# A change to a kernel

A Trainium2 kernel in Tile for eight cores. Each change is traced through the code before it is run; then its result is given, and at the end why.

## The inputs

From the reference program:

~~~python
D_MODEL = 1024
BATCH = 1
SEQ = 1024
DEPTH = 1
N_META = 16
CHUNK = 64
GDN_HEADS = 8
GDN_DK = 128
GDN_DV = 128
GDN_CONV = 4
RET_HEADS = 4
RET_DK = 256
RET_DV = 256
D_FF = 2816
FFN_CONV = 3
ROPE_BASE = 10000.0
EPS = 1e-6
GDN_QK = GDN_HEADS * GDN_DK
GDN_V = GDN_HEADS * GDN_DV
RET_QK = RET_HEADS * RET_DK
RET_V = RET_HEADS * RET_DV
IN_WIDTHS = (GDN_QK, GDN_QK, GDN_V, GDN_V, GDN_HEADS, GDN_HEADS,
             RET_QK, RET_QK, RET_V, RET_V, D_MODEL, D_MODEL)
D_IN = sum(IN_WIDTHS)
SPLIT_IDX = tuple(int(i) for i in np.cumsum(IN_WIDTHS)[:-1])
kernel_name = 'hybrid_gdn_retention_convffn_meta'
_drawn_inputs = setup_float32
def setup_float32(seed: int = 0) -> dict:
    key = jax.random.key(0)
    ks = jax.random.split(key, 16)
    f32 = jnp.float32
    nrm = lambda k, shape, s: jax.random.normal(k, shape, f32) * s
    dt = jnp.exp(jax.random.uniform(ks[6], (DEPTH, GDN_HEADS), f32, math.log(1e-3), math.log(1e-1)))
    return {
        'x': nrm(ks[0], (BATCH, SEQ, D_MODEL), 1.0),
        'meta': nrm(ks[1], (N_META, D_MODEL), 1.0),
        'norm1': 1.0 + nrm(ks[2], (DEPTH, D_MODEL), 0.02),
        'w_in': nrm(ks[3], (DEPTH, D_MODEL, D_IN), D_MODEL ** -0.5),
        'gdn_conv_w': nrm(ks[4], (DEPTH, GDN_CONV, 2 * GDN_QK + GDN_V), GDN_CONV ** -0.5),
        'gdn_a_log': jnp.log(jax.random.uniform(ks[5], (DEPTH, GDN_HEADS), f32, 1.0, 16.0)),
        'gdn_dt_bias': dt + jnp.log(-jnp.expm1(-dt)),
        'gdn_norm': 1.0 + nrm(ks[7], (DEPTH, GDN_DV), 0.02),
        'w_out': nrm(ks[8], (DEPTH, D_MODEL, D_MODEL), D_MODEL ** -0.5),
        'norm2': 1.0 + nrm(ks[9], (DEPTH, D_MODEL), 0.02),
        'w_ffn_up': nrm(ks[10], (DEPTH, D_MODEL, 2 * D_FF), D_MODEL ** -0.5),
        'ffn_conv_w': nrm(ks[11], (DEPTH, FFN_CONV, 2 * D_FF), FFN_CONV ** -0.5),
        'ffn_conv_b': nrm(ks[12], (DEPTH, 2 * D_FF), 0.02),
        'w_ffn_down': nrm(ks[13], (DEPTH, D_FF, D_MODEL), D_FF ** -0.5),
        'norm_f': 1.0 + nrm(ks[14], (D_MODEL,), 0.02),
    }
def setup_float32(seed=0):
    import zlib
    import numpy as np
    out = dict(_drawn_inputs(seed))
    spreads = {}
    factors = {'norm1': 3.116, 'gdn_norm': 8.0, 'norm2': 10.973, 'ffn_conv_b': 22.117, 'norm_f': 23.601}
    for name, (base, spread) in spreads.items():
        noise = np.random.default_rng([zlib.crc32(name.encode()), seed]).standard_normal(out[name].shape)
        drawn = base * np.exp(spread * noise) if base else spread * noise
        out[name] = __import__('jax').numpy.asarray(drawn.astype(out[name].dtype))
    for name, factor in factors.items():
        out[name] = (out[name] * factor).astype(out[name].dtype)
    return out
def setup_inputs():
    return {k: jnp.asarray(v).astype(jnp.bfloat16) for k, v in setup_float32(0).items()}
~~~

## The kernel

This version passes the check below. Parts that the changes do not touch are left out, as marked.

~~~python
import ml_dtypes
import numpy as np
import concourse.bass as bass
from concourse import mybir
from concourse.kernels.custom_comms.mesh import (
    tile_mesh_alltoall_device,
)
from concourse.replica_groups import (
    CoreAddress,
    get_dma_mask_from_physical,
    logical_to_physical_core_id,
)
BF = mybir.dt.bfloat16
F32 = mybir.dt.float32
AF = mybir.ActivationFunctionType
AL = mybir.AluOpType
AX = mybir.AxisListType
NPBF = ml_dtypes.bfloat16
NM = 16
L = 1040
HALF = 528
D = 1024
KT = 8
FF = 2816
NFF = 22
EPS = 1e-6
# ... lines 27 to 41 left out
def chunk(n):
    return (0, NM) if n == 0 else (NM + 128 * (n - 1), 128)
def make_tables():
# ... lines 45 to 50 left out
    cb = np.stack([np.asarray(m, np.float32) for m in consts], 1).astype(NPBF)
# ... lines 52 to 54 left out
    rope = np.stack([np.cos(ang), np.sin(ang)], 1).astype(NPBF)
    pc = np.zeros((8, 128, 32), np.float64)
    mini = np.zeros((8, NM, NM), np.float32)
    for core in range(8):
        r, hf = core // 2, core % 2
        lg = np.log(1.0 - 2.0 ** (-5.0 - r))
        for n in range(5):
            c0, cn = chunk(n)
# ... lines 63 to 71 left out
        ss, cc = q[:, None], q[None, :]
        mini[core] = (ss <= cc) if hf == 0 else -1.0 * (ss > cc)
    return cb, rope, pc.astype(np.float32), mini.astype(NPBF)
def kernel(tc, ins, outs):
    nc = tc.nc
    V, S, G, T = nc.vector, nc.scalar, nc.gpsimd, nc.tensor
# ... lines 78 to 80 left out
    rope_d = nc.inline_tensor(rope_np, name="rope_tab")
    pc_d = nc.inline_tensor(pc_np, name="pc_tab")
    mini_d = nc.inline_tensor(mini_np, name="mini_tab")
    pid = nc.partition_id()
    hf = pid % 2
    rh = pid // 2
    q4 = pid // 4
    x2 = ins["x"][0]
    wi = ins["w_in"][0].rearrange("(k p) c -> p k c", p=128)
    from contextlib import ExitStack
    es = ExitStack()
    with es:
        ps = es.enter_context(tc.tile_pool(name="ps", bufs=2, space=bass.MemoryType.PSUM))
        cst = es.enter_context(tc.tile_pool(name="cst", bufs=1))
        big = es.enter_context(tc.tile_pool(name="big", bufs=1))
        mh = cst.tile([128, 5], F32, name="mh")
        V.memset(mh[:], -0.5)
# ... lines 98 to 113 stand in the diff
        mask2 = cb[:, 4:6, :]
        m1 = cb[:, 6:8, :]
        lmask = cb[:, 8:14, :]
        pc = cst.tile([128, 32], F32, name="pc")
        mini = cst.tile([NM, NM], BF, name="mini")
        eps = cst.tile([128, 1], F32, name="eps")
        V.memset(eps[:], EPS)
# ... lines 121 to 124 left out
        nfb = cst.tile([128, 1024], BF, name="nfb")
        colA = cst.tile([128, 28], F32, name="colA")
        n1, n2, cw = colA[:, 0:8], colA[:, 8:16], colA[:, 16:28]
        stB = cst.tile([88, 2, 128], BF, name="stB")
# ... lines 129 to 138 left out
        def load_ff(pool, i, gate=None):
# ... lines 140 to 145 left out
            for h_ in range(2):
                c0 = h_ * FF + i * 256
# ... lines 148 to 153 left out
        with mx:
            m = mx.enter_context(tc.tile_pool(name="mx", bufs=1))
            wk = mx.enter_context(tc.tile_pool(name="wk", bufs=2))
            wk1 = mx.enter_context(tc.tile_pool(name="wk1", bufs=1))
            w2p = mx.enter_context(tc.tile_pool(name="w2p", bufs=5))
            sx = ExitStack()
            xp = sx.enter_context(tc.tile_pool(name="xp", bufs=9))
            xq = sx.enter_context(tc.tile_pool(name="xq", bufs=2))
# ... lines 162 to 165 left out
            def load_x(i):
                t = xp.tile([128, D], BF, name="xt", tag="xt")
                if i == 0:
                    nc.sync.dma_start(out=t[0:NM, :], in_=ins["meta"][:, :])
                else:
                    nc.sync.dma_start(out=t[:], in_=x2[128 * (i - 1):128 * i, :])
                return t
# ... lines 173 to 181 stand in the diff
                pt = pb([128, KT, 128], "pt", "pr")
                for k in range(KT):
                    T.transpose(pt[:, k, 0:cn], xs[0:cn, k * 128:(k + 1) * 128], ident[0:cn, 0:cn])
                V.tensor_tensor(hnT[:, :, c0:c0 + cn], pt[:, :, 0:cn], n1.unsqueeze(2).to_broadcast([128, KT, cn]), AL.mult)
            offs = [0, 1024, 2048, 3072, 8208]
            LD = nc.sync.dma_start
            LD(out=cb[:, 0:1, :], in_=cb_d[:, 0:1, :])
# ... lines 189 to 198 stand in the diff
            LD(out=pc[:], in_=pc_d[bass.ds(pid, 1), :, :].rearrange("a p c -> p (a c)"))
            LD(out=hd8[:, 0, :], in_=ins["gdn_a_log"][0].partition_broadcast(128))
            LD(out=hd8[:, 1, :], in_=ins["gdn_dt_bias"][0].partition_broadcast(128))
            LD(out=wqkv[0], in_=wi[:, :, bass.ds(pid * 128 + offs[0], 128)])
            LD(out=wqkv[1], in_=wi[:, :, bass.ds(pid * 128 + offs[1], 128)])
            LD(out=cb[:, 1:6, :], in_=cb_d[:, 1:6, :])
            LD(out=wqkv[2], in_=wi[:, :, bass.ds(pid * 128 + offs[2], 128)])
            LD(out=gnb[:], in_=ins["gdn_norm"][0].partition_broadcast(128))
            LD(out=mini[:], in_=mini_d[bass.ds(pid, 1), :, :].rearrange("a p c -> p (a c)"))
            LD(out=cb[:, 6:14, :], in_=cb_d[:, 6:14, :])
            psA = pb([128, 16], "psA", "pr")
            T.transpose(psA[:], stA[:], ident[0:16, 0:16])
            V.tensor_copy(colA[:, 0:16], psA[:])
            gz = m.tile([128, 9, 256], BF, name="gz", tag="Tz")
# ... lines 213 to 215 left out
            for n in range(9):
                norm_tile(n, xts[n])
                if n == 2:
                    diag = m.tile([128, 12, 128], BF, name="diag", tag="Td")
                    psC = pb([128, 12], "psC", "pr")
                    T.transpose(psC[:], stC[:], ident[0:12, 0:12])
                    V.tensor_copy(cw, psC[:])
# ... lines 223 to 229 stand in the diff
                last_gate = S.activation(gz[0:cn, n, 128:256], pg[0:cn, 128:256], AF.Tanh, scale=0.5)
                V.tensor_copy(gab[0:cn, n, :, :], pg[0:cn, 256:272].rearrange("p (a b) -> p a b", a=2))
            oh = pc[:, 15:23]
            V.tensor_tensor(gab[:], gab[:], oh.unsqueeze(1).unsqueeze(1).to_broadcast([128, 9, 2, 8]), AL.mult)
            zz = m.tile([128, 9, 2], F32, name="zz")
            V.tensor_reduce(zz[:], gab[:], AX.X, AL.add)
            hsel = m.tile([128, 2, 8], F32, name="hsel")
            V.tensor_tensor(hsel[:], hd8[:], oh.unsqueeze(1).to_broadcast([128, 2, 8]), AL.mult)
            hs = m.tile([128, 2], F32, name="hs")
            V.tensor_reduce(hs[:], hsel[:], AX.X, AL.add)
            z = m.tile([128, 2, 9], F32, name="z")
            V.tensor_scalar(z[:, 0, :], zz[:, :, 0], hs[:, 1:2], None, AL.add)
# ... lines 242 to 247 left out
            tb = table("natural_log_exp_and_others", last_gate)
# ... lines 249 to 252 left out
            sp = m.tile([128, 2, 9], F32, name="sp")
            V.scalar_tensor_tensor(sp[:], z[:], 0.0, az2[:], AL.max, AL.add)
            lgt = m.tile([128, 9], F32, name="lgt")
            V.tensor_scalar(lgt[:], sp[:, 0, :], ea, -1.0, AL.mult, AL.mult)
            V.memset(lgt[0:128, 0:1], 0.0)
            V.tensor_scalar(lgt[0:NM, 0:1], sp[0:NM, 0, 0:1], az[0:NM, 18:19], -1.0, AL.mult, AL.mult)
            lh = m.tile([128, 2, 9], BF, name="lh")
            V.tensor_copy(lh[:, 0, :], lgt[:])
            V.tensor_tensor(lh[:, 1, :], lgt[:], lh[:, 0, :], AL.subtract)
            lhf = m.tile([128, 2, 9], F32, name="lhf")
            V.tensor_copy(lhf[:], lh[:])
            pcol = pf([128, 3, 9], "pcol", "pr")
            for i, lt in enumerate((tri, strl, ones)):
                for e in range(2):
# ... lines 267 to 272 stand in the diff
            for e in range(2):
                for n in range(9):
                    V.tensor_scalar(LT[:, e, n, :], tri, lhf[:, e, n:n + 1], None, AL.mult)
            ga = m.tile([128, 9, 128], BF, name="ga")
            G.tensor_scalar(ga[:], gz[:, :, 128:256], 0.5, 0.5, AL.mult, AL.add)
# ... lines 278 to 355 stand in the diff
            ptx = pb([128, KT, 128], "ptx", "pr")
            pth = pb([128, KT, 2], "pth", "pr")
            for k in range(KT):
                T.transpose(ptx[:, k, :], xr[:, k * 128:(k + 1) * 128], ident)
                T.transpose(pth[:, k, :], xhs[:, k * 128:(k + 1) * 128], ident[0:2, 0:2])
            V.tensor_copy(xT[:, :, 2:130], ptx[:])
# ... lines 362 to 450 stand in the diff
                V.tensor_copy(St[:, n + 1, :], pst[:])
            sendA = m.tile([128, 8, 130], BF, name="sendA", tag="Td")
            sendB = m.tile([128, 8, 2, 130], BF, name="sendB", tag="Tq")
            for grp in GRPS:
                n0, ng = grp[0], len(grp)
# ... lines 456 to 462 stand in the diff
                    if n > 0:
                        T.matmul(po[C, i, :], lhsT=AQ[:, n, 0, :], rhs=St[:, n, :], start=False, stop=True, skip_group_check=True)
                for i, n in enumerate(grp):
                    jk = wk.tile([128, 128], BF, name="jk", tag="jk")
                    S.activation(jk[C, :], po[C, i, :], AF.Square, accum_out=so[C, 0, i:i + 1])
                V.tensor_tensor(so[C, 1, 0:ng], so[C, 0, 0:ng], fq2[C, gs], AL.mult)
# ... lines 469 to 475 stand in the diff
                if n0 > 0:
                    S.copy(sendA[:, n0 - 1:n0 - 1 + ng, 2:130], pty[:, 0:ng, :])
                nh = min(ng, 8 - n0)
                V.tensor_copy(sendA[:, n0:n0 + nh, 0:2], pty[:, 0:nh, cn - 2:cn])
# ... lines 480 to 486 stand in the diff
                return w
            rqk = rr.tile([128, 2, 2, HALF], BF, name="rqk")
            for j, o in enumerate((4112, 5136)):
                w = load_r(o)
                raw = wk1.tile([128, 2, HALF], BF, name="raw", tag="raw", bufs=2)
                for b in range(2):
                    for g0 in (0, 264):
                        pr = pf([128, 512], "pr", "pp")
                        for k in range(KT):
                            T.matmul(pr[:, 0:264], lhsT=w[:, k, b * 128:(b + 1) * 128], rhs=hh(k, g0, 264), start=(k == 0), stop=(k == KT - 1))
                        S.copy(raw[:, b, g0:g0 + 264], pr[:, 0:264])
                t1 = wk1.tile([128, 2, HALF], BF, name="t1", tag="t1", bufs=2)
                t2 = wk1.tile([128, 2, HALF], BF, name="t2", tag="t2")
                V.tensor_tensor(t1[:], raw[:], rope[:, 0, :].unsqueeze(1).to_broadcast([128, 2, HALF]), AL.mult)
                V.tensor_tensor(t2[:], raw[:], rope[:, 1, :].unsqueeze(1).to_broadcast([128, 2, HALF]), AL.mult)
                V.tensor_tensor(rqk[:, j, 0, :], t1[:, 0, :], t2[:, 1, :], AL.subtract)
                V.tensor_tensor(rqk[:, j, 1, :], t1[:, 1, :], t2[:, 0, :], AL.add)
            wv = load_r(6160)
            vp = rr.tile([128, 5, 256], BF, name="vp")
            vf = rr.tile([NM, 256], BF, name="vf")
            for n in range(5):
                c0, cn = chunk(n)
                pr = pf([128, 256], "prv", "pp")
                for k in range(KT):
                    T.matmul(pr[0:cn, :], lhsT=hh(k, c0, cn), rhs=wv[:, k, :], start=(k == 0), stop=(k == KT - 1))
                S.mul(vp[0:cn, n, :], pr[0:cn, :], pc[0:cn, n:n + 1])
            V.tensor_scalar(vf[:], vp[0:NM, 0, :], pc[0:NM, 25:26], None, AL.mult)
# ... lines 514 to 520 stand in the diff
            scT = rr.tile([128, 5, 128], BF, name="scT")
# ... lines 522 to 533 stand in the diff
                vv = vf[:] if n == 0 else vp[:, n, :]
                for b in range(2):
                    T.matmul(psr[:, b * 256:(b + 1) * 256], lhsT=kr[C, n, b * 128:(b + 1) * 128], rhs=vv, start=(n == 0 and b == 0), stop=(n == 4 and b == 1), skip_group_check=True)
                S.copy(Sr[:, n, :], psr[:])
            sall = big.tile([128, 512], BF, name="sall")
            V.memset(sall[:], 0.0)
            with tc.collective(replica_groups=GROUPS, shared_outs=[sall[:]], sems=1, stream="state") as cc:
                for arm in tc.SwitchCoreId([mybir.EngineType.Pool], n=256):
                    me = arm.logical % 8
                    if me % 2 == 0:
                        pa, mask = peer(arm, me + 1)
                        cc.remote_dma(sall[:], Sr[:, 4, :], remote_sem=cc.sems[0], pid=pa.pnc, routing_id=pa.rid, dma_engine_mask=mask)
# ... lines 546 to 549 left out
            V.tensor_scalar(spr[:], sall[:], pc[:, 23:24], None, AL.mult)
            osb = rr.tile([128, 5, 256], F32, name="osb")
            sor = rr.tile([128, 3, 5], F32, name="sor")
            V.memset(sor[:, 0, :], 0.0)
            for grp in ([0], [1, 2], [3, 4]):
# ... lines 555 to 561 stand in the diff
                    T.matmul(po, lhsT=scT[C, n, C], rhs=vp[C, n, :], start=(i == 0), stop=False, skip_group_check=True)
                    if n > 0:
                        for b in range(2):
                            T.matmul(po, lhsT=rqk[:, 0, b, c0:c0 + cn], rhs=Sr[:, n - 1, b * 256:(b + 1) * 256], start=False, stop=False, skip_group_check=True)
                    for b in range(2):
                        T.matmul(po, lhsT=rqk[:, 0, b, c0:c0 + cn], rhs=spr[:, b * 256:(b + 1) * 256], start=False, stop=(b == 1), skip_group_check=True)
                S.copy(osb[C, n0:n0 + ng, :], por[C, 0:ng, :])
                for i, n in enumerate(grp):
                    jk = wk.tile([128, 256], BF, name="jkr", tag="jkr")
                    S.activation(jk[C, :], osb[C, n, :], AF.Square, accum_out=sor[C, 0, n:n + 1])
            V.tensor_tensor(sor[:, 1, :], sor[:, 0, :], pc[:, 10:15], AL.mult)
            G.tensor_scalar(sor[:, 2, :], sor[:, 1, :], EPS, 1.0, AL.add, AL.mult)
            G.tensor_tensor(sor[:, 2, :], sor[:, 2, :], mh[:, 0:5], AL.pow)
            V.tensor_tensor(sor[:, 2, :], sor[:, 2, :], pc[:, 5:10], AL.mult)
            wgr = load_r(7184)
            wgb = load_r(9232)
            for grp in ([0, 1, 2], [3, 4]):
                pty = pb([128, 3, 2, 128], "ptyb", "pr")
                for i, n in enumerate(grp):
# ... lines 581 to 587 stand in the diff
                    S.activation(gr[C, 0:256], prg[C, 0, :], AF.Silu)
                    S.activation(gr[C, 256:512], prg[C, 1, :], AF.Tanh, scale=0.5)
                    V.scalar_tensor_tensor(gr[C, 0:256], gr[C, 256:512], 1.0, gr[C, 0:256], AL.add, AL.mult)
                    yb = wk.tile([128, 256], BF, name="yb", tag="W")
                    V.scalar_tensor_tensor(yb[C, :], osb[C, n, :], sor[C, 2, n:n + 1], gr[C, 0:256], AL.mult, AL.mult)
                    for b in range(2):
                        T.transpose(pty[:, i, b, C], yb[C, b * 128:(b + 1) * 128], ident[C, C])
                for hh_ in range(2):
                    d0 = 4 * hh_
                    if grp[0] == 0:
                        (S.copy if hh_ else V.tensor_copy)(sendB[:, d0:d0 + 2, :, 2:130], pty[:, 1:3, :, :])
                        V.tensor_copy(sendB[:, d0, :, 0:2], pty[:, 0, :, NM - 2:NM])
                        V.tensor_copy(sendB[:, d0 + 1:d0 + 3, :, 0:2], pty[:, 1:3, :, 126:128])
                    else:
                        last_send = (S.copy if hh_ else V.tensor_copy)(sendB[:, d0 + 2:d0 + 4, :, 2:130], pty[:, 0:2, :, :])
                        V.tensor_copy(sendB[:, d0 + 3, :, 0:2], pty[:, 0, :, 126:128])
            wo = big.tile([128, KT, D], BF, name="wo", tag="H")
            for k in range(KT):
                nc.sync.dma_start(out=wo[:, k, :], in_=ins["w_out"][0].rearrange("(k p) c -> p k c", p=128)[:, k, :])
# ... lines 607 to 615 stand in the diff
            V.tensor_copy(fcol[:].rearrange("p a b -> p (a b)"), pfc[:].rearrange("p a b -> p (a b)"))
            tile_mesh_alltoall_device(tc, recvA[:], sendA[:], "R p S f -> S p R f", replica_groups=GROUPS)
            tile_mesh_alltoall_device(tc, recvB[:], sendB[:].rearrange("p a b c -> p a (b c)"), "R p S f -> S p R f", replica_groups=GROUPS)
        fx = es.enter_context(tc.tile_pool(name="fx", bufs=1, reuse_waits="tile"))
        fw = es.enter_context(tc.tile_pool(name="fw", bufs=3, reuse_waits="tile"))
        yT = fx.tile([128, KT, 130], BF, name="yT")
        V.tensor_tensor(yT[:].rearrange("p (r e) c -> p r e c", e=2), recvA[:].rearrange("p (r e) c -> p r e c", e=2), recvB[:].rearrange("p (r h) f -> p r h f", h=2)[:, :, bass.ds(q4, 1), :].rearrange("p r a (e c) -> p r (a e) c", e=2), AL.add)
        for i in range(NPRE, NPAIR):
            load_ff(fx, i, recvB[0:1, 0, 0:1])
        warm = pf([128, 512], "warm")
        for i in range(16):
            T.matmul(warm[:], lhsT=ident, rhs=sendB[:].rearrange("p a b c -> p (a b c)")[:, 0:512], start=True, stop=True)
# ... lines 628 to 631 left out
        for b0, bn in ((0, 3), (3, 3), (6, 2)):
            pw = pf([128, 3, 130], "pwo", "pp")
# ... lines 634 to 643 left out
        tb = table("natural_log_exp_and_others", last_send)
        order(S.activation(rst[:], pss2[:], AF.Ln, bias=eps[:], scale=1.0 / D), tb)
        rsb = fx.tile([128, 130], F32, name="rsb")
        table("silu_and_others", S.activation(rsb[:], rst[:], AF.Exp, scale=-0.5))
        V.tensor_tensor(h2n[:], h2[:], n2.unsqueeze(2).to_broadcast([128, KT, 130]), AL.mult)
        for k in range(0, KT, 2):
            V.tensor_tensor(hn2[:, k:k + 2, :], h2n[:, k:k + 2, :], rsb[:].unsqueeze(1).to_broadcast([128, 2, 130]), AL.mult)
        pd0 = pf([128, 512], "pd0", "pr")
        pd1 = pf([128, 512], "pd1", "pr")
        pdn = (pd0, pd1)
        for k in range(KT):
            T.matmul(pdn[k // 4][:, (k % 4) * 128:(k % 4 + 1) * 128], lhsT=h2[:, k, 2:130], rhs=ident, start=(k % 4 == 0), stop=False, skip_group_check=True)
        for i in range(NFF):
# ... lines 657 to 663 stand in the diff
                S.activation(t[:], pu[:, 2:130], AF.Identity, bias=fcol[:, 3, blk:blk + 1], scale=fcol[:, 2, blk:blk + 1])
                V.scalar_tensor_tensor(t[:], pu[:, 1:129], fcol[:, 1, blk:blk + 1], t[:], AL.mult, AL.add)
                o_ = fw.tile([128, 128], BF, name="fo", tag=f"fo{h_}")
                V.scalar_tensor_tensor(o_[:], pu[:, 0:128], fcol[:, 0, blk:blk + 1], t[:], AL.mult, AL.add)
                uv.append(o_)
            sa = fw.tile([128, 128], BF, name="sa", tag="sa")
            S.activation(sa[:], uv[0][:], AF.Silu)
            gg = fw.tile([128, 128], BF, name="gg", tag="gg")
            G.tensor_tensor(gg[:], sa[:], uv[1][:], AL.mult)
            for c in range(2):
                T.matmul(pdn[c][:], lhsT=gg[:], rhs=ffw[i][1][:, c * 512:(c + 1) * 512], start=False, stop=(i == NFF - 1), skip_group_check=True)
# ... lines 675 to 689 left out
        with tc.collective(replica_groups=GROUPS, shared_outs=[allo[:]], sems=2, stream="final") as cc:
            for arm in tc.SwitchCoreId([mybir.EngineType.Pool], n=256):
                me = arm.logical % 8
                if me > 0:
                    pa, mask = peer(arm, 0)
                    for c in range(2):
                        cc.remote_dma(allo[:, c, me, :], fin[:, c * 512:(c + 1) * 512], remote_sem=cc.sems[c], pid=pa.pnc, routing_id=pa.rid, dma_engine_mask=mask)
# ... lines 697 to 702 left out
~~~

## The check

Each version is built for the chip and then run in the instruction-level simulator with its race detector on. The run must end, and the outputs must be finite and agree with the reference within bounds. A version can fail by a data race, a semaphore race, a deadlock, NaN or inf, wrong values, a read of memory that it has not written, or a refusal by the build. The simulator fills memory that was never written with NaN and refuses most reads of bytes that still belong to an earlier tile. Tile gives a tile its slot at its first write; tiles of one tag take their slots in the order in which the code first writes them, while other ready work may be reordered; a deadlock over slots is found when the kernel is built. The race detector takes semaphore waits and drains, with what follows from them, as order. Queue order serves between TensorE's matmuls and transposes, except in the row-tile case below; on another engine it does not order a compute instruction's write after an earlier compute instruction's read, whatever the distance. It also counts as data races, when nothing orders them, two engines on one PSUM bank and 32-partition quadrant, reads included; two matmuls from different row tiles of one tiling mode into one bank and quadrant; and two Pool instructions in which different Q7 cores both read or both write the same 16 partitions, the cores being counted from each operand's start partition. A wait on an engine's compute instruction covers its earlier compute instructions. Most reads of SBUF or PSUM bytes last written under another tensor's name are refused, padding included.

## Change 1, to the kernel above

~~~diff
--- before.py
+++ after.py
@@ -98,16 +98,16 @@
         def rsqrt_eps(o, i_):
             G.tensor_scalar(o, i_, EPS, 1.0, AL.add, AL.mult)
             G.tensor_tensor(o, o, mh[0:o.shape[0], 0:o.shape[1]], AL.pow)
-        NB = {"pp": 2, "pc": 4, "pr": 2}
+        NB = {"pp": 2, "ca": 2, "cb": 2, "pr": 2}
         def table(name, after):
             p = S.preload_act_table_set(name)
             order(p, after)
             return p
         def order(later, earlier):
             tc.add_manual_dep(later.ins, earlier.ins.name, mybir.DependencyInfo(mybir.DependencyClass.NoSync, mybir.DependencyReason.DATA), reason="table order")
-        def pf(shape, nm, tag="pc"):
+        def pf(shape, nm, tag="ca"):
             return ps.tile(shape, F32, name=nm, tag=tag, bufs=NB[tag])
-        def pb(shape, nm, tag="pc"):
+        def pb(shape, nm, tag="ca"):
             return ps.tile(shape, BF, name=nm, tag=tag, bufs=NB[tag])
         cb = cst.tile([128, 14, 128], BF, name="cb")
         ident, tri, strl, ones = (cb[:, i, :] for i in range(4))
@@ -173,9 +173,9 @@
             def norm_tile(i, t):
                 c0, cn = chunk(i)
                 sq = xp.tile([128, D], BF, name="sq", tag="sq", bufs=1)
-                ms = xq.tile([128, 1], F32, name="ms", tag="ms")
+                ms = xq.tile([128, 1], F32, name="ms", tag="ms", bufs=4)
                 S.activation(sq[0:cn, :], t[0:cn, :], AF.Square, scale=1.0 / 32.0, accum_out=ms[0:cn, :])
-                rs = xq.tile([128, 1], F32, name="rs", tag="rs")
+                rs = xq.tile([128, 1], F32, name="rs", tag="rs", bufs=4)
                 rsqrt_eps(rs[0:cn, :], ms[0:cn, :])
                 xs = xq.tile([128, D], BF, name="xs", tag="xs")
                 V.tensor_scalar(xs[0:cn, :], t[0:cn, :], rs[0:cn, :], None, AL.mult)
@@ -189,10 +189,10 @@
             xts = [load_x(0), load_x(1)]
             LD(out=stA[0:8, :], in_=ins["norm1"][0].rearrange("(k p) -> k p", p=128))
             LD(out=stA[8:16, :], in_=ins["norm2"][0].rearrange("(k p) -> k p", p=128))
-            xts += [load_x(2), load_x(3)]
             for j, o in enumerate(offs[3:5]):
                 LD(out=wgt[:, :, j * 128:(j + 1) * 128], in_=wi[:, :, bass.ds(pid * 128 + o, 128)])
             LD(out=wgt[:, :, 256:272], in_=wi[:, :, 4096:4112])
+            xts += [load_x(2), load_x(3)]
             for j in range(3):
                 LD(out=stC[4 * j:4 * j + 4, :], in_=ins["gdn_conv_w"][0][:, bass.ds(pid * 128 + 1024 * j, 128)])
             xts += [load_x(i) for i in range(4, 9)]
@@ -223,7 +223,7 @@
                     for j in range(12):
                         V.tensor_scalar(diag[:, j, :], ident, cw[:, j:j + 1], None, AL.mult)
                 c0, cn = chunk(n)
-                pg = pf([128, 512], "pg", "pc")
+                pg = pf([128, 512], "pg", "ca" if n % 2 else "cb")
                 for k in range(KT):
                     T.matmul(pg[0:cn, 0:272], lhsT=hnT[:, k, c0:c0 + cn], rhs=wgt[:, k, :], start=(k == 0), stop=(k == KT - 1))
                 S.activation(gz[0:cn, n, 0:128], pg[0:cn, 0:128], AF.Silu)
@@ -267,6 +267,8 @@
                     T.matmul(pcol[:, i, :], lhsT=lt, rhs=lh[:, e, :], start=(i == 0 and e == 0), stop=(e == 1), skip_group_check=True)
             ecol = m.tile([128, 3, 9], F32, name="ecol")
             S.activation(ecol[:], pcol[:], AF.Exp)
+            beta = m.tile([128, 9], F32, name="beta")
+            exps = [S.activation(beta[:], sp[:, 1, :], AF.Exp, scale=-1.0)]
             neg = m.tile([128, 9], F32, name="neg")
             V.tensor_scalar(neg[:], ecol[:, 0, :], -1.0, None, AL.mult)
             LT = m.tile([128, 2, 9, 128], BF, name="LT", tag="T4")
@@ -278,78 +280,80 @@
             G.tensor_tensor(ga[:], ga[:], gz[:, :, 0:128], AL.mult)
             G.tensor_tensor(ga[:], ga[:], gnb[:].unsqueeze(1).to_broadcast([128, 9, 128]), AL.mult)
             PA = m.tile([128, 9, 3, 128], BF, name="PA")
+            V.memset(PA[:, 0, :, :], 0.0)
             UL = m.tile([128, 9, 128], BF, name="UL")
-            YX = m.tile([128, 9, 2, 128], BF, name="YX")
+            Yt = m.tile([128, 9, 128], BF, name="Yt")
+            Xt = m.tile([128, 9, 128], BF, name="Xt")
             Zt = m.tile([128, 9, 2, 128], BF, name="Zt", tag="Tz")
             AQa = m.tile([128, 9, 2, 128], BF, name="AQa")
-            St = m.tile([128, 9, 128], BF, name="St", tag="Te")
-            GRPS = ([0], [1, 2, 3, 4], [5, 6, 7, 8])
-            E2s = []
+            E2 = m.tile([128, 9, 2, 128], BF, name="E2", tag="TE2")
             er = m.tile([128, 9, 128], BF, name="er", tag="Te")
-            for grp in GRPS:
+            for grp in ([0], [1, 2, 3, 4], [5, 6, 7, 8]):
                 n0, ng = grp[0], len(grp)
                 cn = chunk(n0)[1]
                 C = slice(0, cn)
                 gs = slice(n0, n0 + ng)
-                c0 = chunk(n0)[0]
-                pd = pf([128, 4, 128], "pd")
+                pd = pf([128, 4, 128], "pd", "ca")
                 for e in range(2):
                     T.matmul(pd[C, 0:ng, C], lhsT=strl[:, C], rhs=LT[:, e, gs, C], start=(e == 0), stop=(e == 1))
                 E = wk.tile([128, 4, 128], BF, name="E", tag="E")
-                S.activation(E[C, 0:ng, C], pd[C, 0:ng, C], AF.Exp)
-                pe = pf([128, 4, 128], "pe")
+                exps.append(S.activation(E[C, 0:ng, C], pd[C, 0:ng, C], AF.Exp))
+                pe = pf([128, 4, 128], "pe", "cb")
                 for e in range(2):
                     T.matmul(pe[:, 0:ng, C], lhsT=ones, rhs=LT[:, e, gs, C], start=(e == 0), stop=(e == 1))
-                S.activation(er[:, gs, C], pe[:, 0:ng, C], AF.Exp)
-                for n in grp:
-                    V.tensor_scalar(AQa[:, n, 1, :], ident, ecol[:, 2, n:n + 1], None, AL.mult)
-                E2 = wk1.tile([128, 4, 2, 128], BF, name="E2", tag="E2", bufs=3)
-                V.tensor_tensor(E2[C, 0:ng, :, C], E[C, 0:ng, C].unsqueeze(2).to_broadcast([cn, ng, 2, cn]), mask2[C, :, C].unsqueeze(1).to_broadcast([cn, ng, 2, cn]), AL.mult)
-                E2s.append(E2)
+                exps.append(S.activation(er[:, gs, C], pe[:, 0:ng, C], AF.Exp))
+                V.tensor_tensor(E2[C, gs, :, C], E[C, 0:ng, C].unsqueeze(2).to_broadcast([cn, ng, 2, cn]), mask2[C, :, C].unsqueeze(1).to_broadcast([cn, ng, 2, cn]), AL.mult)
+            tb = table("silu_and_others", exps[0])
+            for e_ in exps[1:]:
+                order(tb, e_)
             u = m.tile([128, 3, 3 + L], BF, name="u", tag="T1")
             V.memset(u[:, :, 0:3], 0.0)
             qkv = m.tile([128, 3, L], BF, name="qkv", tag="Tq")
+            ss = m.tile([128, 2, 9], F32, name="ss")
+            rn = m.tile([128, 2, 9], F32, name="rn")
+            fq = m.tile([128, 9], F32, name="fq")
+            fq2 = m.tile([128, 9], F32, name="fq2")
+            nk = m.tile([128, 9], F32, name="nk")
+            sc = m.tile([128, 9], F32, name="sc")
+            kds = m.tile([128, 9], F32, name="kds")
             GR = [(0, 400), (400, 384), (784, 256)]
-            for gi, (g0, gn) in enumerate(GR):
+            TG = ([0, 1, 2, 3], [4, 5, 6], [7, 8])
+            CT = ("ca", "cb", "ca")
+            for (g0, gn), grp in zip(GR, TG):
+                n0, ng = grp[0], len(grp)
+                gs = slice(n0, n0 + ng)
                 for j in range(3):
                     pq = pf([128, 512], "pq", "pp")
                     for k in range(KT):
                         T.matmul(pq[:, 0:gn], lhsT=wqkv[j][:, k, :], rhs=hnT[:, k, g0:g0 + gn], start=(k == 0), stop=(k == KT - 1))
                     (V.tensor_copy if j != 1 else S.copy)(u[:, j, 3 + g0:3 + g0 + gn], pq[:, 0:gn])
-                for j in range(3):
-                    pcv = pf([128, 512], "pcv", "pp")
+                for j in (1, 0, 2):
+                    pcv = pf([128, 512], "pcv", "pr")
                     for a in range(4):
                         T.matmul(pcv[:, 0:gn], lhsT=diag[:, 4 * j + a, :], rhs=u[:, j, g0 + a:g0 + a + gn], start=(a == 0), stop=(a == 3))
-                    last_silu = S.activation(qkv[:, j, g0:g0 + gn], pcv[:, 0:gn], AF.Silu)
-            sqk = m.tile([128, 2, L], BF, name="sqk", tag="T3")
-            V.tensor_tensor(sqk[:], qkv[:, 0:2, :], qkv[:, 0:2, :], AL.mult)
-            pss = pf([128, 2, 9], "pss", "pr")
-            V.memset(pss[:], 1.0)
-            for n in range(9):
-                c0, cn = chunk(n)
-                for j in range(2):
-                    T.matmul(pss[0:cn, j, n:n + 1], lhsT=sqk[:, j, c0:c0 + cn], rhs=ones[:, 0:1], start=True, stop=True, skip_group_check=True)
-            lqk = m.tile([128, 2, 9], F32, name="lqk")
-            tb = table("natural_log_exp_and_others", last_silu)
-            order(S.activation(lqk[:], pss[:], AF.Ln, bias=eps[:]), tb)
-            fq = m.tile([128, 9], F32, name="fq")
-            S.activation(fq[:], lqk[:, 0, :], AF.Exp, scale=-0.5)
-            V.tensor_scalar(fq[:], fq[:], 128.0 ** -0.5, None, AL.mult)
-            fq2 = m.tile([128, 9], F32, name="fq2")
-            V.scalar_tensor_tensor(fq2[:], fq[:], 1.0 / 128.0, fq[:], AL.mult, AL.mult)
-            nk = m.tile([128, 9], F32, name="nk")
-            S.activation(nk[:], lqk[:, 1, :], AF.Exp, scale=0.5)
-            sc = m.tile([128, 9], F32, name="sc")
-            V.tensor_tensor(sc[:], lqk[:, 1, :], sp[:, 1, :], AL.add)
-            S.activation(sc[:], sc[:], AF.Exp, scale=-1.0)
-            kds = m.tile([128, 9], F32, name="kds")
-            V.tensor_tensor(kds[:], sc[:], ecol[:, 1, :], AL.mult)
+                    order(S.activation(qkv[:, j, g0:g0 + gn], pcv[:, 0:gn], AF.Silu), tb)
+                sqk = wk1.tile([128, 2, 400], BF, name="sqk", tag="raw", bufs=2)
+                V.tensor_tensor(sqk[:, :, 0:gn], qkv[:, 0:2, g0:g0 + gn], qkv[:, 0:2, g0:g0 + gn], AL.mult)
+                pss = pf([128, 2, 4], "pss", "pr")
+                V.memset(pss[:], 1.0)
+                for i, n in enumerate(grp):
+                    c0, cn = chunk(n)
+                    for j in range(2):
+                        T.matmul(pss[0:cn, j, i:i + 1], lhsT=sqk[:, j, c0 - g0:c0 - g0 + cn], rhs=ones[:, 0:1], start=True, stop=True, skip_group_check=True)
+                V.tensor_scalar(ss[:, :, gs], pss[:, :, 0:ng], EPS, None, AL.add)
+                G.tensor_tensor(rn[:, :, gs], ss[:, :, gs], mh[:, 0:1].unsqueeze(1).to_broadcast([128, 2, ng]), AL.pow)
+                V.tensor_tensor(sc[:, gs], rn[:, 1, gs], rn[:, 1, gs], AL.mult)
+                V.tensor_tensor(sc[:, gs], sc[:, gs], beta[:, gs], AL.mult)
+                V.tensor_tensor(nk[:, gs], rn[:, 1, gs], ss[:, 1, gs], AL.mult)
+                V.tensor_tensor(kds[:, gs], sc[:, gs], ecol[:, 1, gs], AL.mult)
+                V.tensor_scalar(fq[:, gs], rn[:, 0, gs], 128.0 ** -0.5, None, AL.mult)
+                V.scalar_tensor_tensor(fq2[:, gs], fq[:, gs], 1.0 / 128.0, fq[:, gs], AL.mult, AL.mult)
             xr = xp.tile([128, D], BF, name="xr", tag="xt")
             nc.sync.dma_start(out=xr[:], in_=x2[bass.ds(pid * 128, 128), :])
             xh0 = xp.tile([2, D], BF, name="xh0", tag="xt")
             xh1 = xp.tile([2, D], BF, name="xh1", tag="xt")
-            nc.scalar.dma_start(out=xh0[:], in_=ins["meta"][14:16, :])
-            nc.scalar.dma_start(out=xh1[:], in_=x2.rearrange("(j t) d -> j t d", t=128)[bass.ds((pid + 7) % 8, 1), 126:128, :].rearrange("a t d -> (a t) d"))
+            nc.sync.dma_start(out=xh0[:], in_=ins["meta"][14:16, :])
+            nc.sync.dma_start(out=xh1[:], in_=x2.rearrange("(j t) d -> j t d", t=128)[bass.ds((pid + 7) % 8, 1), 126:128, :].rearrange("a t d -> (a t) d"))
             xhs = xp.tile([2, D], BF, name="xhs", tag="xt")
             V.tensor_tensor(xhs[:], xh0[:], xh1[:], AL.subtract)
             V.scalar_tensor_tensor(xhs[:], xhs[:], pc[0:2, 24:25], xh1[:], AL.mult, AL.add)
@@ -362,89 +366,86 @@
             V.tensor_copy(xT[:, :, 0:2], pth[:])
             sx.close()
             rr = mx.enter_context(tc.tile_pool(name="rr", bufs=1, reuse_waits="tile"))
-            for grp in GRPS:
+            Rr = m.tile([128, 9, 2, 128], BF, name="Rr")
+            AQ = m.tile([128, 9, 2, 128], BF, name="AQ", tag="T4")
+            St = m.tile([128, 9, 128], BF, name="St", tag="Te2")
+            for gi, grp in enumerate(TG):
+                ct = CT[gi]
                 n0, ng = grp[0], len(grp)
-                c0, cn = chunk(n0)
                 gs = slice(n0, n0 + ng)
-                V.tensor_tensor(AQa[:, gs, 0, 0:cn], qkv[:, 0, c0:c0 + cn * ng].rearrange("p (n c) -> p n c", n=ng), er[:, gs, 0:cn], AL.mult)
-            Rr = m.tile([128, 9, 2, 128], BF, name="Rr", tag="T3")
-            AQ = m.tile([128, 9, 2, 128], BF, name="AQ", tag="T4")
-            for grp, E2 in zip(GRPS, E2s):
-                n0, ng = grp[0], len(grp)
-                cn = chunk(n0)[1]
-                C = slice(0, cn)
-                gs = slice(n0, n0 + ng)
-                c0 = chunk(n0)[0]
-                ptk = pb([128, 4, 2, 128], "ptk")
+                for p0 in range(n0, n0 + ng, 2):
+                    pk = pf([128, 2, 2, 128], "pk", ct)
+                    for i, n in enumerate(range(p0, min(p0 + 2, n0 + ng))):
+                        a0, cn = chunk(n)
+                        C = slice(0, cn)
+                        T.matmul(pk[C, i, 0, C], lhsT=qkv[:, 1, a0:a0 + cn], rhs=qkv[:, 1, a0:a0 + cn], start=(i == 0), stop=False, skip_group_check=True)
+                        T.matmul(pk[C, i, 1, C], lhsT=qkv[:, 1, a0:a0 + cn], rhs=qkv[:, 0, a0:a0 + cn], start=False, stop=True, skip_group_check=True)
+                        V.scalar_tensor_tensor(PA[C, n, 0:2, C], pk[C, i, :, C], sc[C, n:n + 1], E2[C, n, :, C], AL.mult, AL.mult)
+                ptu = pb([128, 4, 128], "ptu", ct)
                 for i, n in enumerate(grp):
-                    a0 = chunk(n)[0]
+                    T.transpose(ptu[:, i, :], PA[:, n, 0, :], ident)
+                S.copy(UL[:, gs, :], ptu[:, 0:ng, :])
+                idb = ident.unsqueeze(1).to_broadcast([128, ng, 128])
+                V.tensor_tensor(Yt[:, gs, :], PA[:, gs, 0, :], m1[:, 0, :].unsqueeze(1).to_broadcast([128, ng, 128]), AL.mult)
+                V.tensor_tensor(Yt[:, gs, :], idb, Yt[:, gs, :], AL.subtract)
+                V.tensor_tensor(Xt[:, gs, :], UL[:, gs, :], m1[:, 1, :].unsqueeze(1).to_broadcast([128, ng, 128]), AL.mult)
+                V.tensor_tensor(Xt[:, gs, :], idb, Xt[:, gs, :], AL.subtract)
+                for lv in range(6):
+                    b = 2 << lv
+                    def cols(t, par):
+                        return t.rearrange("p n (g two b) -> p n g two b", two=2, b=b)[:, :, :, par, :]
+                    def colv(t, par):
+                        return t.rearrange("p (g two b) -> p g two b", two=2, b=b)[:, :, par, :]
+                    Lm = wk1.tile([128, 4, 128], BF, name="Lm", tag="Lm", bufs=4)
+                    G.tensor_tensor(Lm[:, 0:ng, :], UL[:, gs, :], lmask[:, lv, :].unsqueeze(1).to_broadcast([128, ng, 128]), AL.mult)
+                    pw = pf([128, 4, 128], "pw", ct)
+                    for i, n in enumerate(grp):
+                        T.matmul(pw[:, i, :], lhsT=Lm[:, i, :], rhs=Yt[:, n, :], start=(i == 0), stop=True, skip_group_check=True)
+                    W = wk.tile([128, 4, 128], BF, name="W", tag="W", bufs=3)
+                    S.copy(W[:, 0:ng, :], pw[:, 0:ng, :])
+                    pz = pf([128, 2, 4, 64], "pz", ct)
+                    for i, n in enumerate(grp):
+                        T.matmul(pz[:, 0, i, :], lhsT=Xt[:, n, :], rhs=colv(W[:, i, :], 1), start=(i == 0), stop=True, skip_group_check=True)
+                    for i, n in enumerate(grp):
+                        if lv < 5:
+                            T.matmul(pz[:, 1, i, :], lhsT=W[:, i, :], rhs=colv(Xt[:, n, :], 0), start=False, stop=True, skip_group_check=True)
+                    for j, t in enumerate((Yt, Xt)):
+                        if j == 0 or lv < 5:
+                            yv = cols(t[:, gs, :], 1 - j)
+                            V.tensor_tensor(yv, yv, pz[:, j, 0:ng, :].rearrange("p n (g b) -> p n g b", b=b), AL.subtract)
+            for gi, grp in enumerate(TG):
+                (g0, gn) = GR[gi]
+                for n in grp:
+                    a0, cn = chunk(n)
+                    C = slice(0, cn)
+                    V.tensor_tensor(AQa[:, n, 0, C], qkv[:, 0, a0:a0 + cn], er[:, n, C], AL.mult)
+                    V.tensor_scalar(AQa[:, n, 1, :], ident, ecol[:, 2, n:n + 1], None, AL.mult)
+                    ptk = pb([128, 2, 128], "ptk", "pr")
                     for j in range(2):
-                        T.transpose(ptk[C, i, j, :], qkv[:, 1 + j, a0:a0 + cn], ident)
-                for i, n in enumerate(grp):
-                    S.mul(Rr[C, n, 0, :], ptk[C, i, 1, :], nk[C, n:n + 1])
-                    V.tensor_scalar(Rr[C, n, 1, :], ptk[C, i, 0, :], neg[C, n:n + 1], None, AL.mult)
-                    S.mul(PA[C, n, 2, :], ptk[C, i, 0, :], kds[C, n:n + 1])
-                for i, n in enumerate(grp):
-                    a0 = chunk(n)[0]
-                    pk = pf([128, 2, 128], "pk")
-                    T.matmul(pk[C, 0, C], lhsT=qkv[:, 1, a0:a0 + cn], rhs=qkv[:, 1, a0:a0 + cn], start=True, stop=False, skip_group_check=True)
-                    T.matmul(pk[C, 1, C], lhsT=qkv[:, 1, a0:a0 + cn], rhs=qkv[:, 0, a0:a0 + cn], start=False, stop=True, skip_group_check=True)
-                    V.scalar_tensor_tensor(PA[C, n, 0:2, C], pk[C, :, C], sc[C, n:n + 1], E2[C, i, :, C], AL.mult, AL.mult)
-                ptu = pb([128, 4, 128], "ptu")
-                for i, n in enumerate(grp):
-                    T.transpose(ptu[C, i, C], PA[C, n, 0, C], ident[C, C])
-                S.copy(UL[C, gs, C], ptu[C, 0:ng, C])
-                for n in grp:
-                    V.tensor_tensor(YX[C, n, 0, C], PA[C, n, 0, C], m1[C, 0, C], AL.mult)
-                    V.tensor_tensor(YX[C, n, 1, C], UL[C, n, C], m1[C, 1, C], AL.mult)
-                V.tensor_tensor(YX[C, gs, :, C], ident[C, C].unsqueeze(1).unsqueeze(1).to_broadcast([cn, ng, 2, cn]), YX[C, gs, :, C], AL.subtract)
-            for lv in range(6):
-                Lm = m.tile([128, 9, 128], BF, name="Lm", tag="Lm", bufs=2)
-                for grp in GRPS:
-                    n0, ng = grp[0], len(grp)
-                    cn = chunk(n0)[1]
-                    C = slice(0, cn)
-                    gs = slice(n0, n0 + ng)
-                    nl = 3 if cn == NM else 6
-                    if lv >= nl:
-                        continue
-                    G.tensor_tensor(Lm[C, gs, C], UL[C, gs, C], lmask[C, lv, C].unsqueeze(1).to_broadcast([cn, ng, cn]), AL.mult)
-                    pw = pf([128, 4, 128], "pw")
-                    for i, n in enumerate(grp):
-                        T.matmul(pw[C, i, C], lhsT=Lm[C, n, C], rhs=YX[C, n, 0, C], start=True, stop=True, skip_group_check=True)
-                    W = wk.tile([128, 4, 128], BF, name="W", tag="W")
-                    S.copy(W[C, 0:ng, C], pw[C, 0:ng, C])
-                    nj = 1 if lv == nl - 1 else 2
-                    b = 2 << lv
-                    hc = cn // 2
-                    def cols(t, par):
-                        return t.rearrange("p (g two b) -> p g two b", two=2, b=b)[:, :, par, :]
-                    pz = pf([128, 4, 2, 64], "pz")
-                    for i, n in enumerate(grp):
-                        T.matmul(pz[C, i, 0, 0:hc], lhsT=YX[C, n, 1, C], rhs=cols(W[C, i, C], 1), start=True, stop=True, skip_group_check=True)
-                        if nj == 2:
-                            T.matmul(pz[C, i, 1, 0:hc], lhsT=W[C, i, C], rhs=cols(YX[C, n, 1, C], 0), start=True, stop=True, skip_group_check=True)
-                    for j in range(nj):
-                        yv = YX[C, gs, j, C].rearrange("p n (g two b) -> p n g two b", two=2, b=b)[:, :, :, 1 - j, :]
-                        V.tensor_tensor(yv, yv, pz[C, 0:ng, j, 0:hc].rearrange("p n (g b) -> p n g b", b=b), AL.subtract)
-            for pr_ in ([0], [1, 2], [3, 4], [5, 6], [7, 8]):
+                        T.transpose(ptk[C, j, :], qkv[:, 1 + j, a0:a0 + cn], ident)
+                    S.mul(Rr[C, n, 0, :], ptk[C, 1, :], nk[C, n:n + 1])
+                    V.tensor_scalar(Rr[C, n, 1, :], ptk[C, 0, :], neg[C, n:n + 1], None, AL.mult)
+                    S.mul(PA[C, n, 2, :], ptk[C, 0, :], kds[C, n:n + 1])
+            GRPS = ([0], [1, 2, 3], [4, 5, 6], [7, 8])
+            for pr_ in ([0], [1, 2], [3], [4, 5], [6], [7, 8]):
                 n0, ng = pr_[0], len(pr_)
                 cn = chunk(n0)[1]
                 C = slice(0, cn)
                 gs = slice(n0, n0 + ng)
-                pzz = pf([128, 2, 2, 128], "pzz")
+                ct = "cb" if 4 <= n0 <= 6 else "ca"
+                pzz = pf([128, 2, 2, 128], "pzz", ct)
                 for i, n in enumerate(pr_):
-                    T.matmul(pzz[C, i, :, :], lhsT=YX[C, n, 0, C], rhs=Rr[C, n, :, :], start=(i == 0), stop=True, skip_group_check=True)
+                    T.matmul(pzz[C, i, :, :], lhsT=Yt[C, n, C], rhs=Rr[C, n, :, :], start=(i == 0), stop=True, skip_group_check=True)
                 S.copy(Zt[C, gs, :, :], pzz[C, 0:ng, :, :])
                 if n0 > 0:
-                    pa = pf([128, 2, 2, 128], "pa")
+                    pa = pf([128, 2, 2, 128], "pa", ct)
                     for i, n in enumerate(pr_):
                         T.matmul(pa[:, i, :, :], lhsT=Zt[:, n, 1, :], rhs=PA[:, n, 1:3, :], start=(i == 0), stop=True, skip_group_check=True)
-                    V.tensor_tensor(AQ[:, gs, :, :], pa[:], AQa[:, gs, :, :], AL.add)
+                    V.tensor_tensor(AQ[:, gs, :, :], pa[:, 0:ng, :, :], AQa[:, gs, :, :], AL.add)
             for n in range(8):
                 cn = chunk(n)[1]
                 C = slice(0, cn)
-                pst = pf([128, 128], "pst")
+                pst = pf([128, 128], "pst", "pr")
                 T.matmul(pst[:], lhsT=PA[C, n, 2, :], rhs=Zt[C, n, 0, :], start=True, stop=(n == 0))
                 if n > 0:
                     T.matmul(pst[:], lhsT=AQ[:, n, 1, :], rhs=St[:, n, :], start=False, stop=True)
@@ -456,7 +457,8 @@
                 cn = chunk(n0)[1]
                 C = slice(0, cn)
                 gs = slice(n0, n0 + ng)
-                po = pf([128, 4, 128], "po")
+                ct = "cb" if 4 <= n0 <= 6 else "ca"
+                po = pf([128, 4, 128], "po", ct)
                 so = wk.tile([128, 3, 4], F32, name="so", tag="so")
                 for i, n in enumerate(grp):
                     T.matmul(po[C, i, :], lhsT=PA[C, n, 1, C], rhs=Zt[C, n, 0, :], start=(i == 0), stop=(n == 0), skip_group_check=True)
@@ -469,7 +471,7 @@
                 rsqrt_eps(so[C, 2, 0:ng], so[C, 1, 0:ng])
                 V.tensor_tensor(so[C, 2, 0:ng], so[C, 2, 0:ng], fq[C, gs], AL.mult)
                 ya = wk.tile([128, 4, 128], BF, name="ya", tag="E")
-                pty = pb([128, 4, 128], "pty")
+                pty = pb([128, 4, 128], "pty", ct)
                 for i, n in enumerate(grp):
                     V.scalar_tensor_tensor(ya[C, i, :], po[C, i, :], so[C, 2, i:i + 1], ga[C, n, :], AL.mult, AL.mult)
                     T.transpose(pty[:, i, C], ya[C, i, :], ident[C, C])
@@ -480,7 +482,7 @@
             def hh(k, g0, gn):
                 return hnT[:, k, bass.ds(hf * 512 + g0, gn)]
             rope = rr.tile([128, 2, HALF], BF, name="rope")
-            nc.scalar.dma_start(out=rope[:], in_=rope_d[:, :, bass.ds(hf * 512, HALF)])
+            nc.sync.dma_start(out=rope[:], in_=rope_d[:, :, bass.ds(hf * 512, HALF)])
             def load_r(o):
                 w = w2p.tile([128, KT, 256], BF, name="wr", tag="wr")
                 nc.sync.dma_start(out=w[:], in_=wi[:, :, bass.ds(rh * 256 + o, 256)])
@@ -514,7 +516,7 @@
             kr = rr.tile([128, 5, 256], BF, name="kr")
             for n in range(5):
                 c0, cn = chunk(n)
-                ptr = pb([128, 256], "ptr", "pr")
+                ptr = pb([128, 256], "ptr", "pp")
                 for b in range(2):
                     T.transpose(ptr[0:cn, b * 128:(b + 1) * 128], rqk[:, 1, b, c0:c0 + cn], ident)
                 S.copy(kr[0:cn, n, :], ptr[0:cn, :])
@@ -522,12 +524,12 @@
             for n in range(5):
                 c0, cn = chunk(n)
                 C = slice(0, cn)
-                psc = pf([128, 128], "psc", "pr")
+                psc = pf([128, 128], "psc", "pp")
                 for b in range(2):
                     T.matmul(psc[C, C], lhsT=rqk[:, 1, b, c0:c0 + cn], rhs=rqk[:, 0, b, c0:c0 + cn], start=(b == 0), stop=(b == 1))
                 V.tensor_tensor(scT[C, n, C], psc[C, C], mini[:] if n == 0 else tri, AL.mult)
             Sr = rr.tile([128, 5, 512], BF, name="Sr")
-            psr = pf([128, 512], "psr", "pr")
+            psr = pf([128, 512], "psr", "pp")
             for n in range(5):
                 cn = chunk(n)[1]
                 C = slice(0, cn)
@@ -555,7 +557,7 @@
                 n0, ng = grp[0], len(grp)
                 cn = chunk(n0)[1]
                 C = slice(0, cn)
-                por = pf([128, 2, 256], "por", "pr")
+                por = pf([128, 2, 256], "por", "pp")
                 for i, n in enumerate(grp):
                     c0 = chunk(n)[0]
                     po = por[C, i, :]
@@ -581,7 +583,7 @@
                     c0, cn = chunk(n)
                     C = slice(0, cn)
                     prg = pf([128, 2, 256], "prg", "pp")
-                    gr = wk1.tile([128, 512], BF, name="gr", tag="E2", bufs=3)
+                    gr = wk1.tile([128, 512], BF, name="gr", tag="gr", bufs=2)
                     for j, w in enumerate((wgr, wgb)):
                         for k in range(KT):
                             T.matmul(prg[C, j, :], lhsT=hh(k, c0, cn), rhs=w[:, k, :], start=(j == 0 and k == 0), stop=(k == KT - 1), skip_group_check=True)
@@ -607,9 +609,9 @@
             for i in range(NPRE):
                 load_ff(pre, i)
             for tp in range(3):
-                nc.scalar.dma_start(out=stB[44 * (tp % 2):44 * (tp % 2) + 44, tp // 2, :], in_=ins["ffn_conv_w"][0][tp].rearrange("(k p) -> k p", p=128))
-            nc.scalar.dma_start(out=stB[44:88, 1, :], in_=ins["ffn_conv_b"][0].rearrange("(k p) -> k p", p=128))
-            nc.scalar.dma_start(out=nfb[:], in_=ins["norm_f"][:].partition_broadcast(128))
+                nc.sync.dma_start(out=stB[44 * (tp % 2):44 * (tp % 2) + 44, tp // 2, :], in_=ins["ffn_conv_w"][0][tp].rearrange("(k p) -> k p", p=128))
+            nc.sync.dma_start(out=stB[44:88, 1, :], in_=ins["ffn_conv_b"][0].rearrange("(k p) -> k p", p=128))
+            nc.sync.dma_start(out=nfb[:], in_=ins["norm_f"][:].partition_broadcast(128))
             pfc = pb([128, 2, 88], "pfc", "pr")
             for i in range(2):
                 T.transpose(pfc[:, i, :], stB[:, i, :], ident[0:88, 0:88])
@@ -657,7 +659,7 @@
             uv = []
             for h_ in range(2):
                 blk = i + NFF * h_
-                pu = pf([128, 130], "pu")
+                pu = pf([128, 130], "pu", "cb" if h_ else "ca")
                 for k in range(KT):
                     T.matmul(pu[:], lhsT=ffw[i][0][:, k, h_, :], rhs=hn2[:, k, :], start=(k == 0), stop=(k == KT - 1))
                 t = fw.tile([128, 128], F32, name="ft", tag=f"ft{h_}")
~~~

### Trace

1. Hunks in order.
 - PSUM tag "pc" (4 slots) becomes "ca" (2) and "cb" (2); 8 banks in total as before.
 - `ms`, `rs` get 4 slots; the loads of x tiles 2 and 3 move behind `wgt`.
 - `pg` alternates cb/ca.
 - `beta` is new, and the list `exps` is started.
 - `PA[:, 0]` is zeroed; `YX` splits into `Yt`, `Xt`; `E2` becomes one [128,9,2,128] tile; `pd` uses ca, `pe` uses cb.
 - The q/k/v loop works on `TG = ([0,1,2,3],[4,5,6],[7,8])`; `pcv` and `pss` use "pr"; the norms go through `pow` on Pool instead of Ln/Exp.
 - Several loads move from the ACT queue to SP.
 - `pk` becomes [128,2,2,128], holding two chunks; the inverse works on full 128 partitions per group.
 - `Rr`, `AQ`, `St` and the output groups are regrouped; `ptr`, `psc`, `psr`, `por` move to "pp"; `gr` gets its own tag; `pu` uses ca and cb.

2. Shapes of the projection loop. GR (0,400) covers chunks 0 to 3: 16+3·128 = 400. (400,384) covers 4 to 6, and (784,256) covers 7 and 8, ending at 1040. The conv for g0=400 reads `u[:, j, 400+a : ...]`; a=0 needs three columns that the previous trip wrote at `3+g0`. Closed by `u[:, j, 3 + g0:3 + g0 + gn]`. `sqk` has 400 columns and is indexed `c0 - g0`: chunk 3 gives 272 to 400, chunk 8 gives 128 to 256.

3. Norm algebra. Before, `nk = exp(.5 ln(s+eps))` and `sc = exp(-(ln(s+eps)+sp))`. Now `ss = s+EPS`, `rn = ss^-.5`, `nk = rn*ss`, `sc = rn*rn*beta` with `beta = exp(-sp)`. These are equal. Chunk 0 has rows 16 to 127 of `pss` unwritten by a matmul, but `V.memset(pss[:], 1.0)` fills them. Each `pss` column is one matmul with start=True, so a later clear of bits disturbs no open sum. Pool reads `ss` and `mh`, both in SBUF, so the PSUM rule for Pool is kept.

4. Does chunk 0 leave unwritten bytes under the full-width reads? `T.transpose(ptu[:, i, :], PA[:, n, 0, :], ident)` reads all of `PA[:, 0, 0, :]`. `V.memset(PA[:, 0, :, :], 0.0)` wrote all of it, and `PA[C, 0, 0:2, C]` then fills 16×16. `UL`, `Yt`, `Xt` become full; outside the 16×16 block they are the identity or zero, so levels 3 to 5 add zero. `E2[C, 0, :, C]` and `er[:, 0, C]` are read no wider than written, and `AQ` is formed for n>0 only.

5. Inverse levels. `pw` is 4·128 fp32 = 2048 bytes, one bank, and so is `pz`, 2·4·64. `pz[:, 0, 0]` has start=True over all 128 partitions; the others have start=False on disjoint columns whose bits are now clear, hence overwrite. Every matmul there covers all four quadrants, so the clear reaches everything. Column count: 64 columns equal g·b for each lv. This holds.

6. `pk`, with the same idiom. First trip, gi=0, p0=0: i=0 is n=0, cn=16; i=1 is n=1, cn=128. The lines are `T.matmul(pk[C, i, 0, C], ..., start=(i == 0), stop=False` and `start=False` for the second. Only the chunk-0 matmul has start=True, and its output is partitions 0 to 15. The Trainium skill's PSUM page says a `first_mm` matmul clears bits of the whole bank only on the 32-partition quadrants it writes. So partitions 0 to 31 are cleared, and 32 to 127 keep their old bits.

7. What are the old bits? Tag ca before `pk`: `pg` for n=1,3,5,7, then `pd` for [0], [1..4], [5..8]. With two slots, the last two `pd` tiles each hold one slot, and each wrote `pd[C, 0:4, C]` with C=128: all 512 columns on all partitions. The bits at columns 256 to 511, partitions 32 to 127, are therefore set in either slot. ACT's Exp reads do not change bits.

8. Consequence: n=1 writes `pk[0:128, 1, 0, :]` and `pk[0:128, 1, 1, :]` with start=False. Partitions 0 to 31 overwrite; 32 to 127 add k·k onto the earlier tile's `pd`. Nothing writes those bytes under the name `pk` first: there is no memset of `pk`. The addition thus takes in bytes last written under `pd`. The next trip, p0=2 (n=2,3), and all of groups 1 and 2 begin with cn=128 and clear everything.

9. How large is the numeric effect? `pd` holds sums of log decays. The result is multiplied by `sc` and by `E2`, the Exp of chunk 1's own sums. Where the stale sum is large and negative, E2 is probably small if the chunks decay alike, so the pollution may be modest against k·k, limited to chunk 1. The values stay finite. A value check might catch it or not; the use of another tile's bytes is there on every schedule.

10. Other mixed groups? `GRPS = ([0], [1, 2, 3], [4, 5, 6], [7, 8])` and `pr_` keep chunk 0 alone, so `po`, `pzz`, `pa` begin with a full-width start. `psr` writes all 128 partitions from n=0. `por` groups are uniform.

11. Slots and space. `ct` for pr_ [3] is ca and for [4,5], [6] is cb; each tile is released after its own copies, and no group holds more than two of one tag (`po` with `pty`). No cycle appears. SBUF growth: `St` +2304, W +1024, E2 with `gr` +512, Lm −512 bytes; about 3.4 KiB. The total cannot be formed, since lines are left out.

12. Table order: `tb` follows every entry of `exps`, and the Silus follow `tb`. `ecol` is not in the list, but the ScalarE page says a load is put before each activation that needs one, so this costs time only.

13. Forecast: the certain fault is `pk` for n=1, adding onto bytes that still hold `pd`. Since the simulator follows written-bits and refuses bytes of an earlier tile, the accumulation is expected to be stopped as a stale read. If accumulation is not counted as a read, chunk 1 carries a finite error, which would be wrong values or, if small, escape notice.

Verdict before the run: it reads memory that it has not written, or goes out of bounds (chance of passing: 24 in 100).

### Result

The version was refused by the build.

~~~text
AssertionError: In a pool, same tags must have the same bufs, align_bytes and offset, but bufs 2 != 3 or align_bytes 32 != 32 or offset None != None for W
~~~

## Trying a fix

The build refuses tag "W" because tiles of one pool and tag differ in bufs, 2 against 3; align_bytes (32) and offset (None) agree. In pool `wk`, opened with bufs=2, the change gives the inverse's `W` tile bufs=3. The later `yb`, also tag="W", still takes the pool's 2. Both need one count; bufs=3 on `yb` keeps the change's third slot. The other printed shared tags agree. The refusal hides the fault of steps 6 to 8: chunk 0's start clears only quadrant 0 of the `pk` bank, and chunk 1 adds onto `pd` above it. Let every chunk's first matmul into `pk` clear the quadrants it writes: start=True there does so, and chunk 0's finished columns keep their data, since only bits are cleared.

~~~diff
--- before.py
+++ after.py
@@ -379,5 +379,5 @@
                         a0, cn = chunk(n)
                         C = slice(0, cn)
-                        T.matmul(pk[C, i, 0, C], lhsT=qkv[:, 1, a0:a0 + cn], rhs=qkv[:, 1, a0:a0 + cn], start=(i == 0), stop=False, skip_group_check=True)
+                        T.matmul(pk[C, i, 0, C], lhsT=qkv[:, 1, a0:a0 + cn], rhs=qkv[:, 1, a0:a0 + cn], start=True, stop=False, skip_group_check=True)
                         T.matmul(pk[C, i, 1, C], lhsT=qkv[:, 1, a0:a0 + cn], rhs=qkv[:, 0, a0:a0 + cn], start=False, stop=True, skip_group_check=True)
                         V.scalar_tensor_tensor(PA[C, n, 0:2, C], pk[C, i, :, C], sc[C, n:n + 1], E2[C, n, :, C], AL.mult, AL.mult)
@@ -591,5 +591,5 @@
                     S.activation(gr[C, 256:512], prg[C, 1, :], AF.Tanh, scale=0.5)
                     V.scalar_tensor_tensor(gr[C, 0:256], gr[C, 256:512], 1.0, gr[C, 0:256], AL.add, AL.mult)
-                    yb = wk.tile([128, 256], BF, name="yb", tag="W")
+                    yb = wk.tile([128, 256], BF, name="yb", tag="W", bufs=3)
                     V.scalar_tensor_tensor(yb[C, :], osb[C, n, :], sor[C, 2, n:n + 1], gr[C, 0:256], AL.mult, AL.mult)
                     for b in range(2):
~~~

Both users of "W" now ask for three slots of 1024 bytes, so the assertion is met and no space is added beyond the change's own. In `pk` no open sum is cut: chunk 0's two products are complete before chunk 1 starts. What remains open is the SBUF total, about 3.4 KiB higher by step 11 with lines left out, and a slot cycle or a race that the early refusal hid. No such fault is visible in the printed lines. Chance of passing: 76 in 100.

The patched version was refused by the build.

~~~text
ValueError: Not enough space for pool "xq" with 4.25 kb per partition, max_allocated=0 in MemoryType.SB. There was 2.40625 kb per partition left
Pool allocated at kernel.py:161
~~~

### A second try, on top of the first

The run shows that the first fault, "W" with 2 against 3, is gone; another that it hid now shows, so the patch fell short only there. Pool `xq` holds `xs`, 2×2048 bytes, and `ms` and `rs`, 4×32 each: 4352 bytes, the message's 4.25 kb. 2.40625 kb is left, so 1888 bytes are missing. The change's growth takes them: `St` leaves tag "Te" (2304), `W` gains a slot (1024), `gr` leaves the old `E2` slots (net 512). A repair must free 1888 bytes. `gr` and `Lm` tiles both take 1024 bytes in `wk1`; sharing four slots frees 2048. `St` fits the slot of `E2`, whose last reader precedes it, freeing 2304 and staying apart from `er`.

~~~diff
--- before.py
+++ after.py
@@ -369,5 +369,5 @@
             Rr = m.tile([128, 9, 2, 128], BF, name="Rr")
             AQ = m.tile([128, 9, 2, 128], BF, name="AQ", tag="T4")
-            St = m.tile([128, 9, 128], BF, name="St", tag="Te2")
+            St = m.tile([128, 9, 128], BF, name="St", tag="TE2")
             for gi, grp in enumerate(TG):
                 ct = CT[gi]
@@ -584,5 +584,5 @@
                     C = slice(0, cn)
                     prg = pf([128, 2, 256], "prg", "pp")
-                    gr = wk1.tile([128, 512], BF, name="gr", tag="gr", bufs=2)
+                    gr = wk1.tile([128, 512], BF, name="gr", tag="Lm", bufs=4)
                     for j, w in enumerate((wgr, wgb)):
                         for k in range(KT):
~~~

The two edits free 4352 bytes against 1888 missing, leaving 2464 for `xq` and then `rr`, whose printed tiles fit the space of `xp` and `xq`. New waits run forward only: `St` after the `pk` products have read `E2`, `gr` after the last `Lm` tiles, and neither earlier tile depends on the later one, so no slot cycle arises. Left-out lines could still overrun a later pool, or a race may show. Chance of passing: 77 in 100.

The patched version passed the check.

The build refused the first patched version over space, so it showed the tag clash gone. The second patched version passed, though not on a chip. The patch cures both refusals. It gives up separate slots for `gr` and `St`: each waits for the last use of the `Lm` or `E2` tile before it. Neither `start=True` on `pk` nor either of the two space edits was tested alone; by the count each space edit frees more than the 1888 missing bytes, 2048 and 2304. The second try's "leaving 2464 for `xq` and then `rr`" is wrong for `xq`: the 2464 bytes stay free after `xq` has taken its 4352.

## Why change 1 failed

In one pool, equal tags must resolve to the same `bufs`, and by the message to the same `align_bytes` and `offset`; a tile that gives no `bufs` takes the pool's count. Before change 1 neither user of tag "W" gave a count, so both took the pool's.

The runs showed a second refusal. A pool gets its SBUF when it is opened, out of what the pools still open have left. `m`, `wk` and `wk1` stand open before `xq`, so a new tag or an added slot in any of them shrinks what `xq` can get. A tile put on a tag whose slot is already large enough takes nothing more.

On a chip. The build refuses this version, so no program exists and nothing reaches a chip.

The trace in hindsight. Step 1 lists the slots of `ms` and `rs` but leaves out the new `bufs=3` on `W`. Step 11 counted "W +1024" bytes, so the count was taken as space only, and no other user of the tag was looked for. The kernel's printed line for `yb`, which the diff of change 1 does not show, has the tag and no `bufs`; beside `wk` opened with `bufs=2` it shows the clash.

Steps 6 to 8 name a fault that neither refusal reached: `pk` for chunk 1 with `start=False` after a clear of partitions 0 to 31. By the PSUM page of the Trainium skill that reasoning holds. In the patched version each chunk's first matmul into `pk` has `start=True`. What the failing form would have given was not run.

Step 11's growth does not follow from its own figures: 2304+1024+512−512 is 3328 bytes, 3.25 KiB. It also leaves out the small tiles `beta`, `ss`, `rn` and `lqk` and the added slots of `ms` and `rs`; by the printed lines, the removed tag "T3" and the new tag of `Rr` cancel, at 4608 bytes each. It was right that the total could not be formed, but the verdict then gave space no weight, and the second refusal was over 1888 bytes.

Step 13's verdict is right that the version fails and wrong on the kind: the build refused it, so no read of `pk` was reached.

To carry over. When a change adds or alters `bufs=` on a tagged tile, search the same pool for every other tile of that tag, and check that each one resolves to the same count, the pool's default included; `align_bytes` and `offset` must agree too. Where the space total cannot be formed, count the growth exactly and treat it as a risk of refusal.
